# A change to a kernel

A Trainium2 kernel in Tile. Each change is traced through the code before it is run; then its result is given, and at the end why.

## The inputs

From the reference program:

~~~python
D_MODEL = 1024
BATCH = 1
SEQ = 1024
DEPTH = 1
CTX_LEN = 256
GRID_W = 64
CHUNK = 64
EPS = 1e-6
GLA_HEADS = 4
GLA_DK = 64
GLA_DV = 128
GLA_INNER = GLA_HEADS * GLA_DV
GLA_RANK = 16
GLA_GATE_NORM = 16.0
SSD_HEADS = 8
SSD_P = 64
SSD_N = 64
SSD_GROUPS = 2
SSD_INNER = SSD_HEADS * SSD_P
SSD_CONV_DIM = SSD_INNER + 2 * SSD_GROUPS * SSD_N
CONV_K = 3
D_MIX = GLA_INNER + SSD_INNER
D_FF = -(-8 * D_MODEL // (3 * 256)) * 256
PROJ_SIZES = (GLA_HEADS * GLA_DK, GLA_HEADS * GLA_DK, GLA_INNER, GLA_INNER, 2 * GLA_RANK,
              SSD_INNER, SSD_CONV_DIM, 2 * SSD_HEADS)
D_IN_PROJ = sum(PROJ_SIZES)
PROJ_SPLITS = tuple(int(s) for s in np.cumsum(PROJ_SIZES)[:-1])
kernel_name = "hybrid_gla_ssd_prefix_dit_layer"
~~~

The reference program's inputs, by name, type and shape:

~~~text
x: float32 [1, 1024, 1024]
c: float32 [1, 1024]
ctx: float32 [1, 256, 1024]
c_ctx: float32 [1024]
w_mod: float32 [1, 1024, 6144]
b_mod: float32 [1, 6144]
norm_mix_pre: float32 [1, 1024]
norm_mix_post: float32 [1, 1024]
norm_ffn_pre: float32 [1, 1024]
norm_ffn_post: float32 [1, 1024]
w_in: float32 [1, 1024, 2864]
conv_w: float32 [1, 3, 3, 768]
conv_b: float32 [1, 768]
gla_wg_f: float32 [1, 16, 256]
gla_bg_f: float32 [1, 256]
gla_wg_b: float32 [1, 16, 256]
gla_bg_b: float32 [1, 256]
gla_norm: float32 [1, 128]
a_log_f: float32 [1, 8]
a_log_b: float32 [1, 8]
dt_bias_f: float32 [1, 8]
dt_bias_b: float32 [1, 8]
d_skip: float32 [1, 8]
ssd_norm: float32 [1, 512]
w_out: float32 [1, 1024, 1024]
w_gate: float32 [1, 1024, 2816]
w_up: float32 [1, 1024, 2816]
w_down: float32 [1, 2816, 1024]
~~~

## The kernel

This version passes the check below. Parts that the changes do not touch are left out, as marked.

~~~python
from contextlib import ExitStack
import concourse.bass as bass
import concourse.tile as tile
from concourse import mybir
from concourse.masks import make_identity
from concourse._compat import with_exitstack
F16 = mybir.dt.float16
F32 = mybir.dt.float32
I32 = mybir.dt.int32
U8 = mybir.dt.uint8
AF = mybir.ActivationFunctionType
ALU = mybir.AluOpType
MUL, ADD, SUB = ALU.mult, ALU.add, ALU.subtract
P = 128
D = 1024
KT = D // P
T = 1024
TC = 256
NC_CTX = TC // P
NL = T // P
NCH = NC_CTX + NL
TT = T + TC
GW = 64
GR = T // GW
FF = 2816
NF = FF // P
EPS = 1e-6
O_Q, O_K, O_V, O_R, O_LR, O_Z, O_X, O_DT = 0, 256, 512, 1024, 1536, 1568, 2080, 2848
SW = 512.0
# ... lines 30 to 36 stand in the diff
    ctx: ExitStack,
    tc: tile.TileContext,
    x, c, ctxin, c_ctx, w_mod, b_mod, norm_mix_pre, norm_mix_post, norm_ffn_pre, norm_ffn_post,
    w_in, conv_w, conv_b, gla_wg_f, gla_bg_f, gla_wg_b, gla_bg_b, gla_norm,
    a_log_f, a_log_b, dt_bias_f, dt_bias_b, d_skip, ssd_norm, w_out, w_gate, w_up, w_down,
    out, dbg=None,
):
    nc = tc.nc
    V, S, G, PE = nc.vector, nc.scalar, nc.gpsimd, nc.tensor
    x, ctxin, out = x[0], ctxin[0], out[0]
    w_mod, w_in, w_out, w_gate, w_up, w_down = (
        w_mod[0], w_in[0], w_out[0], w_gate[0], w_up[0], w_down[0])
    def rows(ap, n=None):
        return ap.rearrange("(r p) -> r p", p=P)
    cons = ctx.enter_context(tc.tile_pool(name="cons", bufs=1))
    sm = ctx.enter_context(tc.tile_pool(name="sm", bufs=2))
    es_wp = ExitStack()
    wp = es_wp.enter_context(tc.tile_pool(name="wp", bufs=1))
    ar = ctx.enter_context(tc.tile_pool(name="ar", bufs=1, side="right"))
    es_mc = ExitStack()
    mc = es_mc.enter_context(tc.tile_pool(name="mc", bufs=1))
    es_tmp = ExitStack()
    tmp0 = es_tmp.enter_context(tc.tile_pool(name="tmp0", bufs=1))
    pp = ctx.enter_context(tc.tile_pool(name="pp", bufs=8, space=bass.MemoryType.PSUM))
    LN_EXP = "natural_log_exp_and_others"
    nst = [3]
    def psum(shape=(P, 512), dtype=F32, name="ps"):
        return pp.tile(list(shape), dtype, tag="ps", bufs=6, name=name)
    def psum_f(name="pf"):
        return pp.tile([P, 512], F32, tag="pf", bufs=2, name=name)
    ident = cons.tile([P, P], F32, name="ident")
    make_identity(nc, ident)
    ident16 = cons.tile([P, P], F16, name="ident16")
# ... lines 70 to 83 stand in the diff
    G.iota(xj, [[0, 64]], base=0, channel_multiplier=1)
    V.tensor_tensor(xi, xi, xj, ALU.bitwise_xor)
    V.tensor_scalar(xi, xi, 63, None, ALU.bitwise_and)
    lmask = {}
# ... lines 88 to 93 stand in the diff
    vsc = tmp0.tile([16, P], F32, name="vsc")
    nc.sync.dma_start(vsc[0:8, :], rows(c[0]))
    nc.sync.dma_start(vsc[8:16, :], rows(c_ctx))
    col = dict(bm=0, gp=48, gf=56, cb=64, bgf=70, bgb=72, sn=74, gn=78)
    nrow = 79
    vcol = cons.tile([P, nrow], F32, name="vcol")
    cwcol = cons.tile([P, 54], F32, name="cwcol")
    ncol = cons.tile([P, 5], F32, name="ncol")
    sc = cons.tile([P, KT], F32, name="sc")
    sc32 = tmp0.tile([P, KT, 32], F32, name="sc32")
    V.memset(sc32, 0.0)
    sel = tmp0.tile([P, 2], F32, name="sel")
# ... lines 106 to 108 left out
    pt = psum()
    PE.transpose(pt[:, :16], vsc, ident[:16, :16])
# ... lines 111 to 114 left out
    def vc(nm, i, n=1):
        return vcol[:, col[nm] + i:col[nm] + i + n]
    def vec_cols():
        pt = psum()
        PE.transpose(pt[:, :nrow], vs1[:nrow, :], ident[:nrow, :nrow])
        V.tensor_copy(vcol, pt[:, :nrow])
        pt = psum()
        PE.transpose(pt[:, :54], vs2, ident[:54, :54])
# ... lines 123 to 126 left out
    def rstd_act(ss, n, inv_n, name):
        v = sm.tile([P, n], F32, name=f"rv_{name}", tag=f"rv{n}")
        y = sm.tile([P, n], F32, name=f"ry_{name}", tag=f"ry{n}")
        t = sm.tile([P, n], F32, name=f"rt_{name}", tag=f"rt{n}")
        S.activation(y, ss, AF.Ln, scale=inv_n, bias=epsc)
        V.tensor_scalar(v, ss, inv_n, EPS, MUL, ADD)
        S.activation(y, y, AF.Exp, scale=-0.5)
# ... lines 134 to 143 left out
    def split_w(st, nk, ncol, name):
        w = wp.tile([P, 2, nk, ncol], F16, tag="whl", bufs=4, name=f"w_{name}")
        S.activation(w[:, 0], st, AF.Copy, scale=SW)
        V.scalar_tensor_tensor(w[:, 1], st, SW, w[:, 0], MUL, SUB)
        return w
    def mm3(ps, lh, ll, rh, rl, start, stop, on=False):
        PE.matmul(ps, lh, rh, start=start, stop=False, skip_group_check=on)
        PE.matmul(ps, lh, rl, start=False, stop=False, skip_group_check=on)
        PE.matmul(ps, ll, rh, start=False, stop=stop, skip_group_check=on)
    oT = [None] * KT
    hl = [ar.tile([P, 2, T], F16, tag="hA", bufs=8, name=f"hl{k}") for k in range(KT)]
    hcs = [ar.tile([P, 2, 4, TC], F16, tag="hC", bufs=2, name=f"hc{k}") for k in range(2)]
    hc = [hcs[k // 4][:, :, k % 4, :] for k in range(KT)]
    def proj_tok(w, cols, t, ps):
        for wt, k0, nk in w:
            for kk in range(nk):
                k = k0 + kk
                src, o = (hc[k], t * P) if t < NC_CTX else (hl[k], (t - NC_CTX) * P)
# ... lines 162 to 174 left out
    class Feeder:
        def __init__(self):
            self.todo, self.ready, self.cur, self.done, self.owed = [], [], None, set(), 0.0
        def add(self, name, load, work):
            self.todo.append((name, load, work))
        def _preload(self):
            if self.todo and not self.ready:
                name, load, work = self.todo.pop(0)
                self.ready.append((name, work(load())))
        def step(self):
            if self.cur is None:
# ... lines 186 to 188 left out
                self.cur = self.ready.pop()
# ... lines 190 to 196 left out
        def fill(self, us):
# ... lines 198 to 210 left out
    def tok_unit(dst, c0, tiles, name):
        def work(w):
            for t in tiles:
# ... lines 214 to 217 left out
                else:
                    S.activation(dst(t), ps[:, :256], AF.Copy, scale=INV)
                yield 2.6
        F.add(name, lambda: load_tok(c0, name), work)
    def ch_unit(dst, c0, chunks, scale, name):
        def work(w):
            for o0, n in chunks:
                ps = psum_f()
                proj_ch(w, o0, n, ps)
                S.activation(dst()[:, o0:o0 + n], ps[:, :n], AF.Copy, scale=scale)
# ... lines 228 to 232 left out
    def mod_load(j, between=lambda: None):
        for piece in (1, 0):
            wm = tmp0.tile([P, KT, 256], F32, tag="wm", bufs=4, name=f"wm{piece}_{j}")
# ... lines 236 to 239 left out
    def mod_mm(j, piece):
        wm = wms.pop((j, piece))
        ps = psum_f()
        for kk in range(2):
            for q in range(4):
                PE.matmul(ps[32 * q:32 * q + 32, :256], sc32[:, 4 * kk + q, :], wm[:, 4 * kk + q, :],
                          start=(kk == 0), stop=(kk == 1))
        mr = tmp0.tile([P, 256], F32, tag="mr", bufs=2, name="mr")
        tc.keep_in_program_order(S.copy(mr, ps[:, :256]))
        pms[j, piece] = mr
    def mod_fin(j, piece):
        mr = pms.pop((j, piece))
        ps = psum_f()
        for i in range(2):
            PE.matmul(ps[:, 2 * i:2 * i + 2], mr[:, i * P:(i + 1) * P], sel, start=True, stop=True)
        for i in range(2):
            k = 2 * j + i
            if piece:
                t = sm.tile([P, 2], F32, tag="mt", name="mt")
# ... lines 259 to 262 left out
    def load_x(t):
        xt = tmp0.tile([P, D], F32, tag="x", bufs=8, name=f"x{t}")
        src = ctxin[t * P:(t + 1) * P, :] if t < NC_CTX else x[(t - NC_CTX) * P:(t - NC_CTX + 1) * P, :]
        nc.sync.dma_start(xt, src)
        return xt
    def norm_x(xts, dve=()):
        n = len(xts)
        ss = sm.tile([P, n], F32, tag="ssx", name="ssx")
        for i, xt in enumerate(xts):
            jk = tmp0.tile([P, D], F16, tag="jk", bufs=2, name="jk")
# ... lines 273 to 276 left out
        rs = rstd_act(ss, n, 1.0 / D, "x")
        for i, xt in enumerate(xts):
            V.tensor_scalar(xt, xt, rs[:, i:i + 1], None, MUL)
    def mod_split(dst, src, k, s, w, eng):
        hf = tmp0.tile([P, 512], F32, tag="hf", bufs=4, name="hf")
        V.tensor_scalar(hf[:, :w], src, a8[:, k, s:s + 1], b8[:, k, s:s + 1], MUL, ADD)
        S.copy(dst[:, 0], hf[:, :w])
        eng.tensor_tensor(dst[:, 1], hf[:, :w], dst[:, 0], SUB)
    vq = []
    vs1 = tmp0.tile([80, P], F32, name="vs1")
    vs2 = tmp0.tile([54, P], F32, name="vs2")
    for nm, ap, n in (("bm", b_mod[0], 48), ("gp", norm_mix_pre[0], 8),
                      ("gf", norm_ffn_pre[0], 8), ("cb", conv_b[0], 6), ("bgf", gla_bg_f[0], 2),
                      ("bgb", gla_bg_b[0], 2), ("sn", ssd_norm[0], 4), ("gn", gla_norm[0], 1)):
        vq.append(lambda nm=nm, ap=ap, n=n: nc.sync.dma_start(vs1[col[nm]:col[nm] + n, :], rows(ap)))
    vq.append(lambda: nc.sync.dma_start(vs2, conv_w[0].rearrange("a b (m p) -> (a b m) p", p=P)))
    def vnext(n=1):
        for _ in range(n):
            if vq:
                vq.pop(0)()
# ... lines 297 to 305 left out
    xT = [ar.tile([P, T], F32, tag="oS" if k < 4 else "oG", bufs=4, name=f"xT{k}") for k in range(KT)]
    def x_T(k, g, pool):
        ps = pool()
        for i in range(4):
            t = 2 + 4 * g + i
            PE.transpose(ps[:, i * P:(i + 1) * P], xl[t][:, k * P:(k + 1) * P], ident)
        (V.tensor_copy if k % 2 else S.copy)(xT[k][:, g * 512:g * 512 + 512], ps)
# ... lines 313 to 318 left out
    for k in range(KT):
        x_T(k, 0, psum)
    x_T(0, 1, psum)
    x_T(1, 1, psum)
# ... lines 323 to 328 left out
    accs = {(m, i): psum(name=f"cx{m}_{i}") for m in (4, 5, 0) for i in range(2)}
    def proj0(k, ms, halves=(0, 1)):
        for m in ms:
            for i in halves:
                o = slice(i * 512, i * 512 + 512)
                mm3(accs[m, i], wx[m][:, 0, k, :], wx[m][:, 1, k, :], hl[k][:, 0, o], hl[k][:, 1, o],
                    k == 0, k == KT - 1)
    def split_x(k, i, eng):
        o = slice(i * 512, i * 512 + 512)
        mod_split(hl[k][:, :, o], xT[k][:, o], k, 0, 512, eng)
# ... lines 339 to 342 left out
    split_x(1, 0, G)
    wx[0] = split_w(wst[0], KT, P, "x0")
    split_x(1, 1, G)
# ... lines 346 to 349 left out
    for j in range(4):
# ... lines 351 to 355 left out
        for k in (2 * j, 2 * j + 1):
            for i in range(2):
                if j:
                    split_x(k, i, G if k % 2 else V)
# ... lines 360 to 371 left out
    for m in (4, 5, 0):
        xin[m] = ar.tile([P, T], F32, tag="oG", bufs=4, name=f"xin{m}")
        for i in range(2):
            tc.keep_in_program_order(S.activation(xin[m][:, i * 512:(i + 1) * 512], accs[m, i], AF.Copy, scale=INV))
    def conv_lat(m, w, i):
        if i == 0:
            xin[m] = ar.tile([P, T], F32, tag="oG", bufs=4, name=f"xin{m}")
        ps = proj_ch(w, *(LAT0, LAT1)[i], psum_f())
        S.activation(xin[m][:, i * 512:(i + 1) * 512], ps, AF.Copy, scale=INV)
    def taps(m, ag=False):
        acc = ar.tile([P, T], F32, tag="oS" if m in (0, 4, 5) else "oG", bufs=4, name=f"acc{m}")
# ... lines 383 to 394 left out
        def tap_ag(t9):
            cw = cwcol[:, t9 * 6 + m:t9 * 6 + m + 1]
            if t9 == 4:
                S.activation(acc, xin[m], AF.Copy, scale=cw)
# ... lines 399 to 402 left out
            tm = ssd.tile([P, T], F32, tag="zg", bufs=2, name="tm")
            S.activation(tm, xin[m], AF.Copy, scale=cw)
            tr = tm.rearrange("p (r c) -> p r c", c=GW)
            G.tensor_tensor(acr[:, r0:r1, q0:q1], acr[:, r0:r1, q0:q1], tr[:, r0 + dr:r1 + dr, q0 + dc:q1 + dc], ADD)
# ... lines 407 to 409 left out
    def conv_ctx(m, w):
        xc = ssd.tile([P, TC], F32, tag="xc", bufs=2, name=f"xc{m}")
        ps = proj_ch(w, *CTX, psum_f())
        S.activation(xc, ps[:, :256], AF.Copy, scale=INV)
        xcs[m] = xc
    def taps_ctx(m):
        xc = xcs[m]
        ac = ssd.tile([P, TC], F32, tag="ac", bufs=2, name=f"ac{m}")
# ... lines 418 to 421 left out
    def conv_silu(m, acc, ac):
        dst = bmc if m == 4 else cmc if m == 5 else acc
        S.activation(dst, acc, AF.Silu, bias=vc("cb", m))
        if ac is not None:
            S.activation(ac, ac, AF.Silu, bias=vc("cb", m))
        return dst
    def conv_T(dst, ac, tok):
        for t0, t1 in ((0, 2), (2, 6), (6, 10)):
            ps = psum()
            for t in range(t0, t1):
                src = ac[:, t * P:(t + 1) * P] if t < 2 else dst[:, (t - 2) * P:(t - 1) * P]
                PE.transpose(ps[:, (t - t0) * P:(t - t0 + 1) * P], src, ident)
            S.copy(tok[:, t0:t1, :], ps[:, :(t1 - t0) * P].rearrange("p (t c) -> p t c", c=P))
    def decays():
        for t0, t1 in ((0, 8), (8, 10)):
            ps = psum((P, 1024), F16)
            for t in range(t0, t1):
                PE.transpose(ps[:96, (t - t0) * P:(t - t0 + 1) * P], lrt[:, t, :], ident16)
            S.copy(LRT[:, t0 * P:t1 * P], ps[:96, :(t1 - t0) * P])
        pcs = psum()
        pc = pcs[:, :480].rearrange("p (a d n h) -> p a d n h", a=3, d=2, h=8)
        for d, (i_nm, e_nm) in enumerate((("le", "gt"), ("ge", "lt"))):
            PE.matmul(pcs[:, 80 * d:80 * d + 80], tri[i_nm], av80[:, d], start=True, stop=True)
            PE.matmul(pcs[:, 160 + 80 * d:240 + 80 * d], tri[e_nm], av80[:, d], start=True, stop=True)
            PE.matmul(pcs[:, 320 + 80 * d:400 + 80 * d], ones, av80[:, d], start=True, stop=True)
        S.activation(ecum, pc[:, 0], AF.Exp)
        S.activation(wdec, pc[:, 1], AF.Exp)
        for g in range(2):
            hg = slice(4 * g, 4 * g + 4)
            S.activation(etg[0:64, g], pc[0:64, 2, 0, 0:9, hg], AF.Exp)
# ... lines 452 to 457 stand in the diff
    def q4(ap):
        return ap.rearrange("p (h q) -> p h q", q=64)
    def merge_T(kdst, half, src4, nrm):
        ps = psum()
        for i in range(4):
            PE.transpose(ps[:, i * P:(i + 1) * P], src4[i], ident)
        o = slice(half * 512, half * 512 + 512)
        S.activation(oT[kdst][:, 0, o], ps, AF.Copy, scale=nrm)
        V.scalar_tensor_tensor(oT[kdst][:, 1, o], ps, nrm, oT[kdst][:, 0, o], MUL, SUB)
    wx[1] = load_ch(O_X + P, "x1")
    for i in range(2):
# ... lines 469 to 475 left out
    w48 = wp.tile([P, 2, KT, 48], F16, tag="whl", bufs=4, name="w48")
    S.activation(w48[:, 0], st48, AF.Copy, scale=SW)
    V.scalar_tensor_tensor(w48[:, 1], st48, SW, w48[:, 0], MUL, SUB)
    for k2 in range(KT // 2):
        ps = psum_f()
        for kk in range(2):
            for i in range(2):
                PE.transpose(ps[:, kk * 256 + i * P:kk * 256 + i * P + P],
                             xc_[i][:, (2 * k2 + kk) * P:(2 * k2 + kk + 1) * P], ident)
        for kk in range(2):
            k = 2 * k2 + kk
            mod_split(hc[k], ps[:, kk * 256:kk * 256 + 256], k, 1, TC, G if k % 2 else V)
    es_tmp.close()
    feat_es = ExitStack()
    feat = feat_es.enter_context(tc.tile_pool(name="feat", bufs=1))
    dr = ctx.enter_context(tc.tile_pool(name="dr", bufs=1, space=bass.MemoryType.DRAM))
# ... lines 492 to 501 stand in the diff
    LRT = feat.tile([96, TT], F16, name="LRT")
    ps48 = psum()
    p48 = ps48[:, :480].rearrange("p (t c) -> p t c", c=48)
    for t in list(range(2, 10)) + [0, 1]:
        for k in range(KT):
            src, o = (hc[k], t * P) if t < NC_CTX else (hl[k], (t - NC_CTX) * P)
            mm3(p48[:, t, :], src[:, 0, o:o + P], src[:, 1, o:o + P], w48[:, 0, k, :], w48[:, 1, k, :],
                k == 0, k == KT - 1)
    conv_ctx(4, wx[4])
    conv_ctx(0, wx[0])
    dt = feat.tile([P, 2, NCH, 8], F32, name="dt")
    av = feat.tile([P, 2, NCH, 8], F32, name="av")
    av80 = av.rearrange("p d n h -> p d (n h)")
    brow = cons.tile([P, 2, 8], F32, name="brow")
    arow = cons.tile([P, 2, 8], F32, name="arow")
    for d, (bi, al) in enumerate(((dt_bias_f, a_log_f), (dt_bias_b, a_log_b))):
        nc.sync.dma_start(brow[:, d, :], bi.to_broadcast((P, 8)))
        nc.sync.dma_start(arow[:, d, :], al.to_broadcast((P, 8)))
    dskr = cons.tile([P, 8], F32, name="dskr")
    nc.sync.dma_start(dskr, d_skip.to_broadcast((P, 8)))
    e1 = ssd.tile([P, 2, NCH, 8], F32, tag="ti", bufs=2, name="sp1")
    e2 = ssd.tile([P, 2, NCH, 8], F32, tag="ti", bufs=2, name="sp2")
    e3 = ssd.tile([P, 2, NCH, 8], F32, tag="E", bufs=2, name="sp3")
    tc.keep_in_program_order(S.preload_act_table_set(LN_EXP))
    tc.keep_in_program_order(S.activation(arow, arow, AF.Exp))
    for d in range(2):
        V.scalar_tensor_tensor(dt[:, d], p48[:, :, 32 + 8 * d:40 + 8 * d], INV,
# ... lines 529 to 536 stand in the diff
    V.tensor_copy(lrt[:, :, 64:96], lrt[:, :, 0:32])
    V.tensor_scalar(e2, e1, 2.0, None, ADD)
    V.reciprocal(e2, e2)
    V.tensor_tensor(e1, e1, e2, MUL)
    V.tensor_tensor(e2, e1, e1, MUL)
    V.tensor_scalar(e3, e2, 2.0 / 15.0, 2.0 / 13.0, MUL, ADD)
    for m in (11, 9, 7, 5, 3, 1):
        V.tensor_tensor(e3, e3, e2, MUL)
        V.tensor_scalar(e3, e3, 2.0 / m, None, ADD)
    V.tensor_tensor(e3, e3, e1, MUL)
# ... lines 547 to 558 stand in the diff
        a()
        b()
    ac4 = taps_ctx(4)
    conv_silu(4, acc4, ac4)
    conv_T(bmc, ac4, bmt)
    for a, b in zip(tp[4:], tp5[4:]):
        a()
        b()
    conv_ctx(1, wx[1])
    ac0 = taps_ctx(0)
    conv_silu(0, acc0, ac0)
    for i in range(2):
        conv_lat(2, wx[2], i)
    wx[3] = load_ch(O_X + 3 * P, "x3")
    conv_ctx(2, wx[2])
    acc1, tp = taps(1)
    for t_ in tp:
# ... lines 576 to 581 stand in the diff
    xs = [None, None]
    xsl = [None, None]
    zg = [[], []]
    def new_xs(g):
        xs[g] = ssd.tile([P, NCH, 256], F32, tag="xs", bufs=1, name=f"xs{g}")
    def xs_split(g):
        xsl[g] = ssd.tile([P, 2, NL, 256], F16, tag="xsl", bufs=1, name=f"xsl{g}")
    def xs_part(g, i):
        o = slice(2 * i, 2 * i + 2)
        tc.keep_in_program_order(S.copy(xsl[g][:, 0, o], xs[g][:, 2 + 2 * i:4 + 2 * i]))
        G.tensor_tensor(xsl[g][:, 1, o], xs[g][:, 2 + 2 * i:4 + 2 * i], xsl[g][:, 0, o], SUB)
    def z_unit(g):
        def dst(t):
            i = t - NC_CTX
            if i // 4 == len(zg[g]):
                zg[g].append(ssd.tile([P, 4, 256], F32, tag="zg", bufs=2, name=f"zg{g}"))
            return zg[g][i // 4][:, i % 4, :]
        tok_unit(dst, O_Z + 256 * g, range(2, 10), f"z{g}")
    def z_silu(g):
        for z in zg[g]:
            tc.keep_in_program_order(S.activation(z, z, AF.Silu))
    qT, kT = [None, None], [None, None]
    def qk_units(p):
        def kd():
            if kT[p] is None:
                kT[p] = feat.tile([P, TT], F32, tag="kT", bufs=1, name=f"kT{p}")
            return kT[p]
        def qd():
            if qT[p] is None:
                qT[p] = feat.tile([P, T], F32, tag="qT", bufs=1, name=f"qT{p}")
# ... lines 612 to 621 left out
    conv_T(acc0, ac0, xs[0][:, :, 0:P])
# ... lines 623 to 625 left out
    F.fill(FILLS[4])
    conv_T(acc1, ac1, xs[0][:, :, P:256])
    xs_split(0)
    def ssd_states(g, fl):
        hg = slice(4 * g, 4 * g + 4)
        st = ssd.tile([P, 9, 256], F32, tag="st", bufs=1, name=f"st{g}")
        for n in range(9):
            ps = psum()
            for d in range(2):
                t = ORD[d][n]
                xw = ssd.tile([P, 4, 64], F32, tag="xw", bufs=3, name="xw")
                (G if d else V).tensor_tensor(xw, q4(xs[g][:, t, :]), wdec[:, d, t, hg, None].to_broadcast((P, 4, 64)),
                                              MUL)
                PE.matmul(ps[64 * d:64 * d + 64, :256], bmt[:, t, 64 * g:64 * g + 64], xw, start=True, stop=True)
            if n == 0:
                V.tensor_copy(st[:, 0, :], ps[:, :256])
            else:
                V.tensor_tensor(q4(st[:, n, :]), q4(st[:, n - 1, :]),
                                etg[:, g, n, :, None].to_broadcast((P, 4, 64)), MUL)
                V.tensor_tensor(st[:, n, :], st[:, n, :], ps[:, :256], ADD)
            if 5 <= n < 5 + 4:
                xs_part(g, n - 5)
            F.fill(fl)
        return st
# ... lines 650 to 688 stand in the diff
            Gt[ci] = Eh
        def outputs(ci):
            t = ci + NC_CTX
# ... lines 692 to 714 stand in the diff
            zz = zg[g][ci // 4][:, ci % 4, :]
            V.tensor_tensor(zz, zz, ti[:, 1], MUL)
            S.activation(dk, zz, AF.Square, accum_out=ssy[:, ci:ci + 1])
        def norm(half):
# ... lines 719 to 725 stand in the diff
                if half == 0:
# ... lines 727 to 742 stand in the diff
                weights(ci + 1)
            finish(ci, *o)
            side(ci)
            if ci == 3:
                norm(0)
            if ci == 5:
                merge(0)
        norm(1)
        return lambda: merge(1)
    qk_units(0)
    z_unit(1)
# ... lines 754 to 760 left out
    def side0(i):
        for _ in range(3):
            if sidew:
                sidew.pop(0)()
    tc.keep_in_program_order(S.preload_act_table_set(LN_EXP))
    last = ssd_chunks(0, st0, FILLS[2], side0)
    F.fill(FILLS[5])
    last()
    while sidew:
        sidew.pop(0)()
# ... lines 771 to 774 left out
    def r_unit(p):
        def dst(t):
# ... lines 777 to 779 left out
            return rg[p][(t - NC_CTX) // 4][:, (t - NC_CTX) % 4, :]
# ... lines 781 to 786 left out
    def r1_unit():
        def work(w):
            for t in range(2, 10):
                ps = psum_f()
                proj_tok(w, 256, t, ps)
                st = ssd.tile([P, 256], F32, tag="xc", bufs=2, name="r1s")
                S.activation(st, ps[:, :256], AF.Copy, scale=INV)
# ... lines 794 to 798 left out
    F.fill(FILLS[6])
    conv_T(acc2, acs[2], xs[1][:, :, 0:P])
    conv_T(acc3, acs[3], xs[1][:, :, P:256])
# ... lines 802 to 807 left out
    F.fill(FILLS[7])
# ... lines 809 to 813 left out
    def mod_steps(piece, acc):
        def step(k):
            st = wp.tile([P, D], F32, tag="wst", bufs=nst[0], name="wmst")
            nc.sync.dma_start(st, w_mod[k * P:(k + 1) * P, piece * D:(piece + 1) * D])
            if k == 0:
                acc.append(ar.tile([P, D], F32, tag="hC", bufs=2, name=f"macc{piece}"))
# ... lines 820 to 825 left out
    def mod_row(piece, norm, acc):
        nr = wp.tile([P, D], F32, tag="wst", bufs=nst[0], name="nr")
        br = wp.tile([P, D], F32, tag="wst", bufs=nst[0], name="br")
        nc.sync.dma_start(nr, norm.to_broadcast((P, D)))
        nc.sync.dma_start(br, b_mod[:, piece * D:(piece + 1) * D].to_broadcast((P, D)))
        for hf_ in range(2):
            o = slice(hf_ * 512, hf_ * 512 + 512)
            ps = psum()
            PE.matmul(ps, ones, acc[0][:, o], start=True, stop=True)
# ... lines 835 to 838 left out
    def mod_col(piece, acc):
        ps = psum()
        for k in range(KT):
            PE.matmul(ps[:, k:k + 1], acc[0][:, k * P:(k + 1) * P], ones[:, 0:1], start=True, stop=True)
# ... lines 843 to 850 left out
    def load_wo(k):
        st = wp.tile([P, D], F32, tag="wst", bufs=nst[0], name="wost")
        nc.sync.dma_start(st, w_out[k * P:(k + 1) * P, :])
        w = ar.tile([P, 2, D], F16, tag="hA", bufs=8, name=f"wo{k}")
        S.activation(w[:, 0], st, AF.Copy, scale=SW)
        V.scalar_tensor_tensor(w[:, 1], st, SW, w[:, 0], MUL, SUB)
        wo.append(w)
# ... lines 858 to 862 left out
    def side(n, lst=side_work):
        for _ in range(n):
            if lst:
                lst.pop(0)()
    es_gla = ExitStack()
    gla = es_gla.enter_context(tc.tile_pool(name="gla", bufs=1))
# ... lines 869 to 873 left out
    W96 = gla.tile([96, 2, 256], F16, name="W96")
    V.tensor_scalar(W96, wg32, SW, None, MUL)
    V.scalar_tensor_tensor(W96[64:96], wg32[64:96], SW, W96[64:96], MUL, SUB)
    LEVELS = (64, 32, 16, 8, 4, 2, 1, 0)
    cums = {}
    def gates(p):
        cum = cums[p] = []
        for d in range(2):
            gt = gla.tile([P, TT], F32, tag="kh", bufs=2, name="gt")
            bcol = vc("bgf" if d == 0 else "bgb", p)
            b4 = sm.tile([P, 1], F32, tag="b4", name="b4")
            V.tensor_scalar(b4, bcol, 1.0 / INV, None, MUL)
            nb = sm.tile([P, 1], F32, name="nb")
            V.tensor_scalar(nb, bcol, -1.0, None, MUL)
            cm = gla.tile([P, TT], F32, tag=f"cum{d}", bufs=1, name=f"cum{d}")
            for o0, n in (LAT0, LAT1, CTX):
                ps = psum()
                PE.matmul(ps[:, :n], W96[:, d, p * P:(p + 1) * P], LRT[:, o0:o0 + n], start=True, stop=True)
                m = cm[:, o0:o0 + n]
                V.tensor_scalar(m, ps[:, :n], b4, 0.0, ADD, ALU.min)
                V.scalar_tensor_tensor(gt[:, o0:o0 + n], m, -2.0, ps[:, :n], MUL, ADD)
            S.activation(gt, gt, AF.Exp, scale=-INV, bias=nb)
            S.activation(gt, gt, AF.Ln, bias=1.0)
            V.scalar_tensor_tensor(gt, cm, INV, gt, MUL, SUB)
            if d == 0:
                V.tensor_tensor_scan(cm, rmask, gt, 0.0, MUL, ADD)
            else:
                V.tensor_tensor_scan(cm[:, ::-1], rmask, gt[:, ::-1], 0.0, MUL, ADD)
            cum.append(cm)
            F.fill(FILLS[9])
    def gla_pair(p, after_levels):
        v = gla.tile([P, NCH, 256], F32, tag="v", bufs=1, name=f"v{p}")
# ... lines 906 to 910 left out
        F.fill(FILLS[8])
# ... lines 912 to 918 left out
        def khat(d):
# ... lines 920 to 922 left out
            V.tensor_tensor(ch3(kh), tot.to_broadcast((P, NCH, P)), c3, SUB)
            S.activation(kh, kh, AF.Exp, scale=1.0 / 16)
            G.tensor_tensor(kh, kh, kT[p], MUL)
            et = sm.tile([P, NCH], F32, tag=f"et{d}", name="et")
            S.activation(et, tot.rearrange("p n o -> p (n o)"), AF.Exp, scale=1.0 / 16)
            kts.append(kh)
            ets.append(et)
        def states(d):
            kh, et = kts[d], ets[d]
            kht = gla.tile([P, NCH, P], F32, tag="kht", bufs=1, name="kht")
            for t0, t1 in ((0, 4), (4, 8), (8, 10)):
                ps = psum()
                for t in range(t0, t1):
                    PE.transpose(ps[:, (t - t0) * P:(t - t0 + 1) * P], kh[:, t * P:(t + 1) * P], ident)
                S.copy(kht[:, t0:t1, :], ps[:, :(t1 - t0) * P].rearrange("p (t c) -> p t c", c=P))
            F.fill(FILLS[10])
            F.need(f"v{p}")
            st = gla.tile([P, NL, P], F32, tag=f"St{d}", bufs=1, name=f"St{d}")
            order = ORD[d]
            prev = None
            for n0 in range(0, 9, 4):
                grp = order[n0:n0 + 4]
                ps = psum()
                for i, t in enumerate(grp):
                    for hh in range(2):
                        PE.matmul(ps[64 * hh:64 * hh + 64, i * P:(i + 1) * P], kht[:, t, 64 * hh:64 * hh + 64],
                                  v[:, t, hh * P:(hh + 1) * P], start=True, stop=True)
                for i, t in enumerate(grp):
                    u = ps[:, i * P:(i + 1) * P]
                    if prev is None:
                        dst = sm.tile([P, P], F32, tag="gs0", name="gs0")
                        V.tensor_copy(dst, u)
                    else:
                        nxt = t - NC_CTX + (1 if d == 0 else -1)
                        if t == order[1]:
                            nxt = 0 if d == 0 else NL - 1
# ... lines 959 to 961 left out
            St.append(st)
        qp, kp = qT[p], kT[p][:, TC:]
        At = [gla.tile([P, NL, P], F32, tag="At", bufs=2, name=f"At{hh}") for hh in range(2)]
        Ad = [gla.tile([P, NL, 64], F32, tag="Ad", bufs=2, name=f"Ad{hh}") for hh in range(2)]
        ops = {}
        def operands(li):
            lv = LEVELS[li]
            if li % 2:
                eq = ar.tile([P, T], F32, tag="oG", bufs=4, name="eq")
                ek = ar.tile([P, T], F32, tag="oG", bufs=4, name="ek") if lv else None
            else:
                eq = gla.tile([P, T], F32, tag="eq", bufs=2, name="eq")
                ek = gla.tile([P, T], F32, tag="eq", bufs=2, name="ek")
            if lv == 0:
                S.activation(eq, qp, AF.Copy, scale=2.0)
                ops[li] = eq, kp
                return
            nb = T // (2 * lv)
# ... lines 980 to 983 left out
            fm = bf[:, :, 0, lv - 1:lv].to_broadcast((P, nb, lv))
            bm_ = bb[:, :, 1, 0:1].to_broadcast((P, nb, lv))
            V.tensor_tensor(e4[:, :, 0], bb[:, :, 0], bm_, SUB)
            V.tensor_tensor(e4[:, :, 1], bf[:, :, 1], fm, SUB)
            G.tensor_tensor(k4[:, :, 0], fm, bf[:, :, 0], SUB)
            G.tensor_tensor(k4[:, :, 1], bm_, bb[:, :, 1], SUB)
            S.activation(eq, eq, AF.Exp, scale=1.0 / 16)
            S.activation(ek, ek, AF.Exp, scale=1.0 / 16)
            V.tensor_tensor(eq, eq, qp, MUL)
            (V if p == 0 and li == 0 else G).tensor_tensor(ek, ek, kp, MUL)
            ops[li] = eq, ek
        def products(li):
            eq, ek = ops.pop(li)
            out_ = [psum().rearrange("p (c i) -> p c i", c=NL) for _ in range(2)]
            for ci in range(NL):
                for hh in range(2):
                    hs = slice(64 * hh, 64 * hh + 64)
                    for b in range(2):
                        j0 = ci * P + 64 * b
                        i0 = ci * P + 64 * (b ^ (LEVELS[li] == 64))
                        PE.matmul(out_[hh][64 * b:64 * b + 64, ci, :], ek[hs, j0:j0 + 64], eq[hs, i0:i0 + 64],
                                  start=True, stop=True)
            return out_
        def place(li, prods):
            lv = LEVELS[li]
            for hh in range(2):
                if lv == 64:
                    for b in range(2):
                        o = slice(64 * b, 64 * b + 64)
                        S.copy(At[hh][o, :, 64 - 64 * b:128 - 64 * b], prods[hh][o])
                elif lv == 32:
                    S.copy(Ad[hh], prods[hh])
                else:
                    V.copy_predicated(Ad[hh], lmask[max(1, 2 * lv)][:, None, :].to_broadcast((P, NL, 64)), prods[hh])
                if lv == 0:
                    for b in range(2):
                        o = slice(64 * b, 64 * b + 64)
                        (S.copy if b else G.tensor_copy)(At[hh][o, :, o], Ad[hh][o])
        operands(0)
        khat(0)
        F.fill(FILLS[11])
        operands(1)
        extra = {0: lambda: khat(1), 2: lambda: states(0), 4: lambda: states(1)}
        for li in range(len(LEVELS)):
# ... lines 1028 to 1031 left out
            F.fill(FILLS[12])
# ... lines 1033 to 1040 left out
        for d in range(2):
            e = gla.tile([P, T], F32, tag="eq", bufs=2, name="qe")
            S.activation(e, cum[d][:, TC:], AF.Exp, scale=1.0 / 16)
            (V if d == 0 else G).tensor_tensor(e, e, qp, MUL)
            qe.append(e)
# ... lines 1046 to 1049 left out
        for hh in range(2):
            oT[2 * p + hh] = ar.tile([P, 2, T], F16, tag="oG", bufs=4, name=f"oT{2 * p + hh}")
        ssg = sm.tile([P, 2, NL], F32, tag="ssg", name="ssg")
        def outputs(hh, i):
            hs = slice(64 * hh, 64 * hh + 64)
            ps = psum()
            p4 = ps.rearrange("p (c q) -> p c q", c=4)
            for cc in range(4):
                ci = 4 * i + cc
                cs = slice(ci * P, (ci + 1) * P)
                PE.matmul(p4[:, cc, :], At[hh][:, ci, :], v[:, ci + NC_CTX, hh * P:(hh + 1) * P],
                          start=True, stop=False)
                PE.matmul(p4[:, cc, :], qe[0][hs, cs], St[0][hs, ci, :], start=False, stop=False)
                PE.matmul(p4[:, cc, :], qe[1][hs, cs], St[1][hs, ci, :], start=False, stop=True)
            for cc in range(4):
                jk = sm.tile([P, P], F32, tag="jkg", bufs=1, name="jkg")
# ... lines 1066 to 1068 left out
            rs = rstd_act(ssg[:, hh, 4 * i:4 * i + 4], 4, 1.0 / P, "g")
            V.tensor_tensor(rr, rr, rs[:, :, None].to_broadcast((P, 4, P)), MUL)
# ... lines 1071 to 1074 left out
        for n, (hh, i) in enumerate(todo):
            outputs(hh, i)
            if p == 0:
                F.fill(FILLS[13])
            else:
                out_mm(n // 2, n % 2, (0, 6), psum_f() if n < 2 else psum())
# ... lines 1081 to 1083 left out
        if p == 0:
            F.fill(FILLS[14])
# ... lines 1086 to 1093 left out
    def out_mm(t, dh, ks, ps=None):
        if ps is not None:
            ops_[t, dh] = ps
        o = slice(t * P, (t + 1) * P)
        od = slice(dh * 512, dh * 512 + 512)
# ... lines 1099 to 1113 left out
    x2d = [dr.tile([P, D], F32, name=f"x2d{t}") for t in range(NL)]
# ... lines 1115 to 1118 left out
    B11, B21, B22 = (p_h2.tile([P, 4, 2, 512], F16, name=n) for n in ("B11", "B21", "B22"))
# ... lines 1120 to 1123 left out
    def out_tile(t):
        x2 = p_t2.tile([P, D], F32, tag="x2", bufs=4, name="x2")
        nc.sync.dma_start(x2, x[t * P:(t + 1) * P, :])
        ss = sm.tile([P, 2], F32, tag="sso", name="sso")
        jk = sm.tile([P, D], F16, tag="sg", bufs=2, name="jk2")
        pss = []
        for dh in range(2):
            od = slice(dh * 512, dh * 512 + 512)
            if t > 1:
                out_mm(t, dh, (0, KT), psum())
            ps = ops_.pop((t, dh))
            S.activation(jk[:, od], ps, AF.Square, scale=INV, accum_out=ss[:, dh:dh + 1])
            pss.append(ps)
        s1 = sm.tile([P, 1], F32, tag="s1", name="s1")
        V.tensor_tensor(s1, ss[:, 0:1], ss[:, 1:2], ADD)
        rs = rstd_act(s1, 1, 1.0 / D, "o")
        V.tensor_scalar(s1, rs, INV, None, MUL)
        for dh in range(2):
            od = slice(dh * 512, dh * 512 + 512)
            y = ft("y")
            V.scalar_tensor_tensor(y, pss[dh], s1, m2r[0][:, od], MUL, MUL)
            (G if dh and t < 6 else V).tensor_tensor(x2[:, od], x2[:, od], y, ADD)
        s2 = sm.tile([P, 1], F32, tag="s2", name="s2")
        S.activation(jk, x2, AF.Square, accum_out=s2)
        nc.sync.dma_start(x2d[t], x2)
        rs = rstd_act(s2, 1, 1.0 / D, "o2")
        xt = p_t2.tile([P, D], F32, tag="xn2", bufs=4, name="xn2")
        S.activation(xt, x2, AF.Copy, scale=rs)
        xn[t] = xt
    hf0 = [p_t2.tile([P, 512], F32, name=f"hf0_{k}") for k in range(KT)]
    def h2_T(k, half, hf, act):
        ps = psum()
# ... lines 1156 to 1227 left out
    def prod(ps, key, n, start=True):
# ... lines 1229 to 1414 left out
    def pass1(s):
# ... lines 1416 to 1420 left out
        a1, a2 = a_split(hidf[fa][:, 0]), a_split(hidf[fb][:, 0])
# ... lines 1422 to 1448 left out
    X = [psum() for _ in range(4)]
# ... lines 1450 to 1473 left out
    def gain(t, dh, c, eng, ot=None, c0=0):
        n = c.shape[-1]
        jk = sm.tile([P, 512], F32, tag="sg", bufs=2, name="jkf")
# ... lines 1477 to 1482 left out
    def last(t, ots, a=0):
        s1 = sm.tile([P, 1], F32, tag="s1", name="s1f")
        V.tensor_tensor(s1, ssf[:, t, a:a + 1], ssf[:, t, 1:2], ADD)
        rs = rstd_act(s1, 1, 1.0 / D, "f")
# ... lines 1487 to 1520 left out
def kernel(**inputs):
# ... lines 1522 to 1528 left out
    for name in _INS:
        a = _np.ascontiguousarray(inputs[name])
        arrays[f"in_{name}_dram"] = a
        args.append(nc.dram_tensor(f"in_{name}_dram", a.shape, _mybir.dt.from_np(a.dtype), kind="ExternalInput").ap())
    for i, (shape, dtype) in enumerate(_OUTS):
        dt = _mybir.dt.from_np(_np.dtype(dtype))
        args.append(nc.dram_tensor(f"out_{i}_dram", shape, dt, kind="ExternalOutput").ap())
# ... lines 1536 to 1540 left out
~~~

## The check

Each version is built for the chip and then run in the instruction-level simulator with its race detector on. The run must end, and the outputs must be finite and agree with the reference within bounds. A version can fail by a data race, a semaphore race, a deadlock, NaN or inf, wrong values, a read of memory that it has not written, or a refusal by the build. The simulator fills memory that was never written with NaN and refuses most reads of bytes that still belong to an earlier tile. Tile gives a tile its slot at its first write; tiles of one tag take their slots in the order in which the code first writes them, while other ready work may be reordered; a deadlock over slots is found when the kernel is built.

## Change 1, to the kernel above

~~~diff
--- before.py
+++ after.py
@@ -30,7 +30,7 @@
 SH = 8.0
 SHID = 4.0
 INV = 1.0 / (SW * SH)
-SA = 256.0
+SL = 2048.0
 FILLS = (2, 1.0, 3.2, 2.5, 4.6, 3.4, 8, 8.0, 0.5, 4.6, 4, 5.0, 2.7, 3.4, 4.0)
 @with_exitstack
 def dit_layer_kernel(
@@ -70,14 +70,6 @@
     G.tensor_copy(ident16, ident)
     ones = cons.tile([P, P], F32, name="ones")
     G.memset(ones, 1.0)
-    tri, tri16 = {}, {}
-    for nm, op, cm, pat in (("le", ALU.is_ge, -1, 1), ("lt", ALU.is_gt, -1, 1),
-                            ("ge", ALU.is_ge, 1, -1), ("gt", ALU.is_gt, 1, -1)):
-        tri[nm] = mc.tile([P, P], F32, name=f"tri_{nm}")
-        G.affine_select(out=tri[nm], in_=ones, compare_op=op, fill=0.0, base=0,
-                        pattern=[[pat, P]], channel_multiplier=cm)
-        tri16[nm] = mc.tile([P, P], F16, name=f"tri16_{nm}")
-        G.tensor_copy(tri16[nm], tri[nm])
     xi = tmp0.tile([P, 64], I32, name="xi")
     xj = tmp0.tile([P, 64], I32, name="xj")
     G.iota(xi, [[1, 64]], base=0, channel_multiplier=0)
@@ -88,6 +80,32 @@
     for w in (32, 16, 8, 4, 2, 1):
         lmask[w] = mc.tile([P, 64], U8, name=f"lm{w}")
         V.tensor_scalar(lmask[w], xi, float(w), None, ALU.is_lt)
+    xp = tmp0.tile([P, 1], I32, name="xp")
+    xb = tmp0.tile([P, 1], I32, name="xb")
+    G.iota(xp, [[0, 1]], base=0, channel_multiplier=1)
+    pcol = mc.tile([P, 16], F32, name="pcol")
+    isF, isG, cF, cs_, c1_ = [pcol[:, i:i + 1] for i in range(5)]
+    hF = [pcol[:, 8 + h:9 + h] for h in range(4)]
+    hG = [pcol[:, 12 + h:13 + h] for h in range(4)]
+    V.tensor_scalar(xb, xp, 16, None, ALU.bitwise_and)
+    V.tensor_scalar(isF, xb, 0.0, None, ALU.is_equal)
+    V.tensor_scalar(isG, xb, 16.0, None, ALU.is_equal)
+    V.tensor_scalar(xb, xp, 12, None, ALU.bitwise_and)
+    V.tensor_scalar(cs_, xb, 0.0, None, ALU.is_equal)
+    for s in (4.0, 8.0):
+        V.tensor_scalar(c1_, xb, s, None, ALU.is_equal)
+        V.scalar_tensor_tensor(cs_, c1_, 1.0 / SL, cs_, MUL, ADD)
+    V.tensor_tensor(cF, cs_, isF, MUL)
+    V.tensor_scalar(xb, xp, 3, None, ALU.bitwise_and)
+    for h in range(4):
+        V.tensor_scalar(c1_, xb, float(h), None, ALU.is_equal)
+        V.tensor_tensor(hF[h], c1_, isF, MUL)
+        V.tensor_tensor(hG[h], c1_, isG, MUL)
+        V.tensor_tensor(hG[h], hG[h], cs_, MUL)
+    gind = mc.tile([P, 2], F32, name="gind")
+    V.tensor_scalar(xb, xp, 64, None, ALU.bitwise_and)
+    for g in range(2):
+        V.tensor_scalar(gind[:, g:g + 1], xb, 64.0 * g, None, ALU.is_equal)
     rmask = mc.tile([P, TT], F16, name="rmask")
     V.memset(rmask, 1.0)
     V.memset(rmask.rearrange("p (n l) -> p n l", l=P)[:, :, 0:1], 0.0)
@@ -452,6 +470,39 @@
             S.activation(etg[64:128, g, 0:2], pc[64:128, 2, 1, 1::-1, hg], AF.Exp)
             S.activation(etg[64:128, g, 2:9], pc[64:128, 2, 1, 9:2:-1, hg], AF.Exp)
         V.tensor_tensor(wdec, wdec, dt, MUL)
+    def decay_factors():
+        pcc = psum()[:, :128].rearrange("p (d n g h) -> p d n g h", d=2, n=NL, g=2)
+        for d in range(2):
+            PE.matmul(pcc[:, d], tric[d], e1[:, d, NC_CTX:], start=True, stop=True)
+        X = ssd.tile([P, NL, 2, 2, 2, 4], F32, tag="Eh", bufs=2, name="X")
+        rX = ssd.tile([P, 64, 4], F32, tag="Eh", bufs=2, name="rX")
+        A = ssd.tile([P, 64, 4, 4], F16, tag="ti", bufs=2, name="A")
+        for d in range(2):
+            V.tensor_copy(X[:, :, :, d, 0], pcc[:, d])
+            V.tensor_tensor(X[:, :, :, d, 1], lnd[:, d].rearrange("p n (g h) -> p n g h", g=2), X[:, :, :, d, 0], SUB)
+        x64 = X.rearrange("p n g d y h -> p (n g d y) h")
+        V.memset(A[:, :, 3], 0.0)
+        S.copy(A[:, :, 0], x64)
+        V.tensor_tensor(rX, x64, A[:, :, 0], SUB)
+        S.activation(A[:, :, 1], rX, AF.Copy, scale=SL)
+        V.scalar_tensor_tensor(A[:, :, 2], rX, SL, A[:, :, 1], MUL, SUB)
+        a2 = A.rearrange("p (n q) s h -> p n (q s h)", n=NL)
+        pT = psum((P, T), F16)
+        for n in range(NL):
+            PE.transpose(pT[:, n * P:(n + 1) * P], a2[:, n], ident16)
+        S.activation(Lw, pT, AF.Identity, scale=isG, bias=cF)
+        for h in range(4):
+            S.activation(Rr[:, :, h], pT.rearrange("p (n i) -> p n i", i=P), AF.Identity, scale=hF[h], bias=hG[h])
+    def skip_factors():
+        pr = ssd.tile([P, T], F32, tag="zg", bufs=2, name="pr")
+        V.tensor_tensor(pr, bmc, cmc, MUL)
+        pcb = psum()[:, :16].rearrange("p (n g) -> p n g", g=2)
+        for n in range(NL):
+            PE.matmul(pcb[:, n], pr[:, n * P:(n + 1) * P], gind, start=True, stop=True)
+        for g in range(2):
+            hg = slice(4 * g, 4 * g + 4)
+            V.tensor_tensor(dco[:, :, hg], dt[:, 1, NC_CTX:, hg], pcb[:, :, g:g + 1].to_broadcast((P, NL, 4)), MUL)
+        V.tensor_tensor(dco, dco, dskr[:, None, :].to_broadcast((P, NL, 8)), ADD)
     ORD = ([0, 1] + list(range(2, 9)), [1, 0] + list(range(9, 2, -1)))
     def ch3(ap):
         return ap.rearrange("p (n l) -> p n l", l=P)
@@ -492,10 +543,25 @@
     r1d = dr.tile([T, 256], F32, name="r1d")
     es_ssd = ExitStack()
     ssd = es_ssd.enter_context(tc.tile_pool(name="ssd", bufs=1))
+    trs = ssd.tile([P, NCH, 256], F32, tag="xs", bufs=1, name="trs")
+    tri = {}
+    for i, (nm, op, cm, pat) in enumerate((("le", ALU.is_ge, -1, 1), ("lt", ALU.is_gt, -1, 1),
+                                           ("ge", ALU.is_ge, 1, -1), ("gt", ALU.is_gt, 1, -1))):
+        tri[nm] = trs[:, i, :P]
+        G.affine_select(out=tri[nm], in_=ones, compare_op=op, fill=0.0, base=0,
+                        pattern=[[pat, P]], channel_multiplier=cm)
+    below = ssd.tile([P, P], U8, name="below")
+    G.tensor_copy(below, tri["gt"])
+    tric = [trs[:, 4 + d, :P] for d in range(2)]
+    V.tensor_scalar(tric[0], tri["le"], tri["le"][:, 63:64], None, SUB)
+    V.tensor_scalar(tric[1], tri["ge"], tri["ge"][:, 64:65], None, SUB)
     bmt = ssd.tile([P, NCH, P], F32, name="bmt")
     bmc = ssd.tile([P, T], F32, name="bmc")
     cmc = ssd.tile([P, T], F32, name="cmc")
     cmd = ar.tile([P, T], F32, tag="oS", bufs=4, name="cmd")
+    Lw = ssd.tile([P, T], F16, name="Lw")
+    Rr = ssd.tile([P, NL, 4, P], F16, name="Rr")
+    dco = ssd.tile([P, NL, 8], F32, name="dco")
     ecum = feat.tile([P, 2, NCH, 8], F32, name="ecum")
     wdec = feat.tile([P, 2, NCH, 8], F32, name="wdec")
     etg = feat.tile([P, 2, 9, 4], F32, name="etg")
@@ -529,8 +595,8 @@
                                brow[:, d, None, :].to_broadcast((P, NCH, 8)), MUL, ADD)
     S.activation(e1, dt, AF.Abs)
     S.activation(e1, e1, AF.Exp, scale=-1.0)
-    lrf = ssd.tile([P, NCH, 32], F32, tag="M", bufs=2, name="lrf")
-    lrt = ssd.tile([P, NCH, 96], F16, tag="M", bufs=2, name="lrt")
+    lrf = ssd.tile([P, NCH, 32], F32, tag="Eh", bufs=2, name="lrf")
+    lrt = ssd.tile([P, NCH, 96], F16, tag="Eh", bufs=2, name="lrt")
     V.tensor_scalar(lrf, p48[:, :, 0:32], SH * INV, None, MUL)
     V.tensor_copy(lrt[:, :, 0:32], lrf)
     V.tensor_tensor(lrt[:, :, 32:64], lrf, lrt[:, :, 0:32], SUB)
@@ -547,12 +613,17 @@
     V.scalar_tensor_tensor(dt, dt, 0.0, e3, ALU.max, ADD)
     for d in range(2):
         V.scalar_tensor_tensor(av[:, d], dt[:, d], -1.0, arow[:, d, None, :].to_broadcast((P, NCH, 8)), MUL, MUL)
-    a16 = feat.tile([P, 2, 2, NCH, 8], F16, name="a16")
-    V.tensor_scalar(e1, av, -250.0, SA, ALU.max, MUL)
-    V.tensor_copy(a16[:, 0], e1)
-    V.tensor_tensor(a16[:, 1], e1, a16[:, 0], SUB)
+    lnd = ssd.tile([P, 2, NL, 8], F32, tag="E", bufs=2, name="lnd")
+    dtl = dt[:, :, NC_CTX:]
+    V.tensor_scalar(lnd, dtl, 1e-37, None, ALU.max)
+    S.activation(lnd, lnd, AF.Ln)
+    S.activation(e2[:, :, 0:NL], lnd, AF.Exp, scale=-1.0)
+    V.tensor_tensor(e2[:, :, 0:NL], e2[:, :, 0:NL], dtl, MUL)
+    V.scalar_tensor_tensor(lnd, e2[:, :, 0:NL], -1.0, lnd, ADD, ADD)
+    V.tensor_scalar(e1, av, -250.0, None, ALU.max)
     wx[2] = load_ch(O_X + 2 * P, "x2")
     decays()
+    decay_factors()
     acc0, tp = taps(0)
     acc5, tp5 = taps(5, True)
     for a, b in zip(tp[:4], tp5[:4]):
@@ -576,6 +647,7 @@
         t_()
     ac1 = taps_ctx(1)
     conv_silu(5, acc5, None)
+    skip_factors()
     nc.sync.dma_start(cmd[64:128], cmc[0:64])
     nc.sync.dma_start(cmd[0:64], cmc[64:128])
     conv_silu(1, acc1, ac1)
@@ -650,39 +722,22 @@
     def ssd_chunks(g, st, fl, side):
         hg = slice(4 * g, 4 * g + 4)
         ssy = sm.tile([P, NL], F32, tag="ssy", name="ssy")
-        Rt, Et, Gt = {}, {}, {}
-        def build_r(ci):
-            t = ci + NC_CTX
-            for d, (nm, eng) in enumerate((("le", V), ("ge", G))):
-                for hq in range(2):
-                    r = ssd.tile([P, 4, P], F16, tag=f"R{d}{hq}", bufs=1, name="R")
-                    eng.tensor_tensor(r, tri16[nm][:, None, :].to_broadcast((P, 4, P)),
-                                      a16[:, hq, d, t, hg, None].to_broadcast((P, 4, P)), MUL)
-                    Rt[ci, d, hq] = r
+        Et, Gt = {}, {}
         def scores(ci):
-            t = ci + NC_CTX
             cs = slice(ci * P, (ci + 1) * P)
-            pg, pd = psum(), psum()
+            pg, pd, pb = psum(), psum(), psum()
+            for d, ps in enumerate((pd, pb)):
+                o = slice(64 * g + 32 * d, 64 * g + 32 * d + 32)
+                PE.matmul(ps, Lw[o, cs], Rr[o, ci].rearrange("r h i -> r (h i)"), start=True, stop=True)
             PE.matmul(pg[:, :P], bmc[64 * g:64 * g + 64, cs], cmc[64 * g:64 * g + 64, cs], start=True, stop=True)
-            n = 0
-            for d, nm in enumerate(("gt", "lt")):
-                for hq in range(2):
-                    PE.matmul(pd, tri16[nm], Rt.pop((ci, d, hq)), start=(n == 0), stop=(n == 3))
-                    n += 1
+            pd, pb = [ps.rearrange("p (h i) -> p h i", i=P) for ps in (pd, pb)]
+            V.copy_predicated(pd, below[:, None, :].to_broadcast((P, 4, P)), pb)
             E = ssd.tile([P, 4, P], F32, tag="E", bufs=2, name="E")
-            S.activation(E, pd.rearrange("p (h i) -> p h i", i=P), AF.Exp, scale=1.0 / SA)
-            M = ssd.tile([P, 4, P], F32, tag="M", bufs=2, name="M")
-            M2 = sm.tile([P, 4, P], F32, tag="sg", bufs=2, name="M2")
-            for h in range(4):
-                S.activation(M[:, h, :], tri["le"], AF.Copy, scale=dt[:, 0, t, 4 * g + h:4 * g + h + 1])
-            for h in range(4):
-                S.activation(M2[:, h, :], tri["ge"], AF.Copy, scale=dt[:, 1, t, 4 * g + h:4 * g + h + 1])
-            G.tensor_tensor(M, M, M2, ADD)
-            Et[ci] = E, M, pg
+            S.activation(E, pd, AF.Exp)
+            Et[ci] = E, pg
         def weights(ci):
-            E, M, pg = Et.pop(ci)
+            E, pg = Et.pop(ci)
             V.tensor_tensor(E, E, pg[:, None, :P].to_broadcast((P, 4, P)), MUL)
-            V.tensor_tensor(E, E, M, MUL)
             Eh = ssd.tile([P, 2, 4, P], F16, tag="Eh", bufs=2, name="Eh")
             S.copy(Eh[:, 0], E)
             V.tensor_tensor(Eh[:, 1], E, Eh[:, 0], SUB)
@@ -692,23 +747,21 @@
             cs = slice(ci * P, (ci + 1) * P)
             Eh = Gt.pop(ci)
             ti = ssd.tile([P, 2, 256], F32, tag="ti", bufs=2, name="ti")
-            pis = []
+            pi = psum().rearrange("p (d q) -> p d q", d=2)
             for d, cmx in enumerate((cmc, cmd) if g == 0 else (cmd, cmc)):
-                pi = psum()
-                PE.matmul(pi[:, :256], cmx[64 * d:64 * d + 64, cs],
+                PE.matmul(pi[:, d], cmx[64 * d:64 * d + 64, cs],
                           st[64 * d:64 * d + 64, (ci + 1) if d == 0 else (8 - ci), :], start=True, stop=True)
-                pis.append(pi)
             py = psum()
             for h in range(4):
                 hs = slice(64 * h, 64 * h + 64)
                 mm3(py[:, hs], Eh[:, 0, h, :], Eh[:, 1, h, :], xsl[g][:, 0, ci, hs], xsl[g][:, 1, ci, hs], True, True)
             dk = ssd.tile([P, 256], F32, tag="dk", bufs=2, name="dk")
-            G.tensor_tensor(q4(dk), q4(xs[g][:, t, :]), dskr[:, hg, None].to_broadcast((P, 4, 64)), MUL)
-            return ti, pis, py, dk
-        def finish(ci, ti, pis, py, dk):
+            G.tensor_tensor(q4(dk), q4(xs[g][:, t, :]), dco[:, ci, hg, None].to_broadcast((P, 4, 64)), MUL)
+            return ti, pi, py, dk
+        def finish(ci, ti, pi, py, dk):
             t = ci + NC_CTX
-            for d in range(2):
-                V.tensor_tensor(q4(ti[:, d]), q4(pis[d][:, :256]), ecum[:, d, t, hg, None].to_broadcast((P, 4, 64)), MUL)
+            V.tensor_tensor(ti.rearrange("p d (h q) -> p d h q", q=64), pi.rearrange("p d (h q) -> p d h q", q=64),
+                            ecum[:, :, t, hg, None].to_broadcast((P, 2, 4, 64)), MUL)
             G.tensor_tensor(dk, dk, ti[:, 0], ADD)
             V.tensor_tensor(ti[:, 1], ti[:, 1], py[:, :256], ADD)
             V.tensor_tensor(ti[:, 1], ti[:, 1], dk, ADD)
@@ -719,7 +772,7 @@
             rs = rstd_act(ssy[:, 4 * half:4 * half + 4], 4, 1.0 / 256, f"y{half}")
             for i in range(4):
                 zz = zg[g][half][:, i, :]
-                V.tensor_scalar(zz, zz, rs[:, i:i + 1], None, MUL)
+                S.activation(zz, zz, AF.Copy, scale=rs[:, i:i + 1])
         def merge(half):
             for kk in range(2):
                 kd = 4 + 2 * g + kk
@@ -727,16 +780,12 @@
                     oT[kd] = ar.tile([P, 2, T], F16, tag="oS", bufs=4, name=f"oT{kd}")
                 merge_T(kd, half, [zg[g][half][:, i, kk * P:(kk + 1) * P] for i in range(4)],
                         ncol[:, 2 * g + kk:2 * g + kk + 1])
-        build_r(0)
         scores(0)
-        build_r(1)
         F.fill(fl)
         weights(0)
         for ci in range(NL):
             if ci + 1 < NL:
                 scores(ci + 1)
-            if ci + 2 < NL:
-                build_r(ci + 2)
             F.fill(fl)
             o = outputs(ci)
             if ci + 1 < NL:
~~~

### Trace

**Step 1. The diff, hunk by hunk.**
- Constants: `SA` goes, `SL = 2048.0` comes.
- `tri`/`tri16` leave pool `mc`. `pcol` [P,16], `gind` [P,2] enter `mc`; `xp`, `xb` enter `tmp0`.
- New `decay_factors` (tags `Eh`, `ti`, three PSUM views) and `skip_factors` (tag `zg`).
- `trs` (tag `xs`, bufs 1) holds `tri` and `tric`; `below`, `Lw`, `Rr`, `dco` are added.
- `lrf`/`lrt` move from tag `M` to `Eh`.
- `a16` goes; `lnd` (tag `E`) comes; `e1` becomes the clamped `av`.
- `skip_factors()` follows `conv_silu(5, ...)`.
- `scores` uses `pg, pd, pb`; `M` and `R` go. `outputs` merges two `pis` banks into one `pi`; `norm` scaling moves to ScalarE.

**Step 2. Selector columns.** Row index of `a2` is (q s h), q = (g d y): bit 6 is g, bit 5 d, bit 4 y, bits 3-2 s, bits 1-0 h. `isF` tests bit 4 clear, `isG` bit 4 set. `cs_` is 1 at s=0, 1/2048 at s=1 and 2, 0 at s=3. `hF[3]` is column 11 and `hG[3]` is column 15, inside 16. All are written by VectorE before their use.

**Step 3. Does the factored product give the old exponent?** `Lw` rows hold `cs_` for y=0 and G for y=1. `Rr[..h]` holds F for y=0 and `cs_` for y=1, zero for other heads. Over 32 rows the product is F(i)+G(j), with G = ln dt(j) − F(j). `tric[0]` is `le` minus column 63, so F(i) is the sum to i less the sum to 63; the offset cancels. The old exponent, j < k ≤ i, is the same. `tric[1]` uses column 64 for the backward side. The value agrees.

**Step 4. Can fp16 overflow?** |F| is at most 64·250 = 16000, below 65504. The residual is at most 4, times 2048 is 8192. 1/2048 is exact in fp16. `1e-37` clamps the log near −85, and `Exp` with scale −1 gives about 1e37, finite. No infinity follows.

**Step 5. Diagonal.** `below` is `gt`, j > i, so the diagonal keeps forward dt. Previously it also carried dt backward times B·C. `skip_factors` computes `dt[:, 1] * pcb + dskr`, with `pcb` the B·C of the same token per group, and `dk` multiplies by `dco`. The missing term is restored.

**Step 6. Wrong-triangle values.** `V.copy_predicated(pd, below..., pb)` precedes `Exp`; forward entries below the diagonal could be large positive, but are replaced first. There is one PSUM data input, an SBUF mask and an fp32 PSUM output. By the Trainium skill's PSUM page, VectorE may take one PSUM tensor input and write 4-byte dtypes there, so the operands fit.

**Step 7. Tag `Eh`.** Order: `lrf`, `lrt`, `X`, `rX`, then `Eh`. `X` needs `lrf`, last read by the `SUB` into `lrt[:, :, 32:64]`. `rX` needs `lrt`, last read in `decays()`, which is written earlier. No cycle.

**Step 8. Tags `ti`, `E`, `xs`, `zg`.** `A` needs a slot of `e1`/`e2`. The `pcc` matmuls read `e1` without needing `A`, and `e2` finished earlier. `lnd` takes the second `E` slot and is read before `E` tiles. `trs` is last read by the `tric` matmuls; `xs0` is first written by the later `conv_T`. `pr` reads `bmc` and `cmc` after their Silu writes. None waits on a later tile.

**Step 9. Shapes.** `pcc[:, d]` is [P,8,2,4] against `e1[:, d, NC_CTX:]` [P,8,8]: 64 columns each, dimensions differ. The Trainium skill does not say whether the builder compares more than the count; open, and no fault is shown. The merged `finish` multiply has three free dimensions [2,4,64], as does the `ecum` activation. `pT` is 1024 fp16, 2048 bytes, one bank.

**Step 10. Space.** In `ssd`, `M` (2·2048) and `R` (4·1024) free 8192 bytes; `Lw` 2048, `Rr` 8192, `dco` 256, `below` 128 add 10624: plus 2432. `mc` loses 3072 and gains under 100; `feat` loses 640. The three together shrink.

**Step 11. PSUM slots.** `scores` takes three and `outputs` two. `pd`/`pb` free after `Exp`/copy, independently of `pi`. Six slots suffice.

**Step 12. Row tiles in `scores`.** For g=0, d=0 reads rows 0-31 and d=1 rows 32-63, but they write different tiles, `pd` and `pb`. `pg` is a third. No bank is shared there.

**Step 13. Row tiles in `outputs`.** Do the two inter-chunk products share a bank? `pi = psum().rearrange("p (d q) -> p d q", d=2)` is one 2 KiB tile. At ci=0, g=0: d=0 reads `cmc[0:64, 0:128]` and `st[0:64, 1, :]` into columns 0-255. d=1 reads `cmd[64:128, 0:128]` and `st[64:128, 8, :]` into columns 256-511. Both write all 128 partitions, hence all four quadrants of one bank. Row tiles are 0-63 and 64-127 of one tiling mode, issued back to back. The removed code called `pi = psum()` inside the loop, a bank each.

Does queue order close it? The Trainium skill's PSUM page says different row tiles may not access one bank at the same time and software must synchronise them; two such writes raise the collision, even at disjoint columns. Its TensorE page says different row groups run concurrently, starting about 4 ns apart. Tile gives two TensorE instructions queue order only, excepting exactly this case from its bank safety. No printed wait stands between them. The conflict recurs at ci=4 and ci=7 and for g=1, where `cmd`/`cmc` swap but rows stay 64d.

**Step 14. Is the sharing found elsewhere?** In GLA `products`, `out_[hh]` gives each 64-row half its own tile. GLA `outputs` keeps one `hs` per `ps`, so its half-row products stay in one row tile. `py` matmuls use all 128 rows. The new `pi` is the only printed pair of opposite halves in one bank.

**Step 15. Weighing.** The arithmetic, slots and space hold. The standing fault is `pi`: two concurrent row tiles into one bank, first met at ci=0 of `ssd_chunks(0, ...)`. The forecast is a PSUM bank conflict, reported as a data race. The doubt is whether the check models concurrency between row tiles; the shape in step 9 is a smaller one.

Verdict before the run: it fails with a data race (chance of passing: 36 in 100).

### Result

The version failed with a data race.

~~~text
PsumBankConflict: PSUM bank conflict (core 0): PE WRITE(ps_2085) and the earlier PE WRITE(ps_2085) both use PSUM bank 1, partitions 0-31, and nothing orders them: the earlier instruction is PE instruction #2050 and engine PE is only synchronized with PE instructions through #1995. PSUM collision: two Tensor Engine matmuls from different row tiles (stationary operands at SBUF partitions 0 and 64, tiling mode 64x128) write the same PSUM bank quadrant (partitions 0-127 and 0-127) without ordering. The PE array runs different row tiles of one tiling mode concurrently; on trn2 this is NRT error 1004 (PSUM_COLLISION) at 4 or more fp32 columns per matmul and silently wrong sums at 1-2 columns.
Prior Instruction I-2086 :  PE Matmult wait:S[DVE_49]>=300 out=[dt.float32@ps_2085_set:[[512, 128], [1, 256]]] in=[dt.float32@st0_1747_set+256:[[2304, 64], [1, 256]], dt.float32@cmc_940_set:[[1024, 64], [1, 128]]] start_tensor_calc=True stop_tensor_calc=True tile_size=(64, 128) tile_position=(0, 0)  update:S[PE_49]++1
Current Instruction I-2087 :  PE Matmult wait:S[DMAHW4_49]>=96 out=[dt.float32@ps_2085_set+256:[[512, 128], [1, 256]]] in=[dt.float32@st0_1747_set+149504:[[2304, 64], [1, 256]], dt.float32@cmd_941_set+65536:[[1024, 64], [1, 128]]] start_tensor_calc=True stop_tensor_calc=True tile_size=(64, 128) tile_position=(64, 0)  update:S[PE_49]++1
~~~

## Trying a fix

Step 13 found this fault: ps_2085 is `pi` in `outputs`. I-2086 (`cmc`, tile_position (0, 0)) and I-2087 (`cmd`, (64, 0)) write its halves in bank 1 unordered. Each direction needs its own PSUM tile, and `finish` must read both.

~~~diff
--- before.py
+++ after.py
@@ -748,7 +748,7 @@
             Eh = Gt.pop(ci)
             ti = ssd.tile([P, 2, 256], F32, tag="ti", bufs=2, name="ti")
-            pi = psum().rearrange("p (d q) -> p d q", d=2)
+            pi = [psum() for _ in range(2)]
             for d, cmx in enumerate((cmc, cmd) if g == 0 else (cmd, cmc)):
-                PE.matmul(pi[:, d], cmx[64 * d:64 * d + 64, cs],
+                PE.matmul(pi[d][:, :256], cmx[64 * d:64 * d + 64, cs],
                           st[64 * d:64 * d + 64, (ci + 1) if d == 0 else (8 - ci), :], start=True, stop=True)
             py = psum()
@@ -761,6 +761,6 @@
         def finish(ci, ti, pi, py, dk):
             t = ci + NC_CTX
-            V.tensor_tensor(ti.rearrange("p d (h q) -> p d h q", q=64), pi.rearrange("p d (h q) -> p d h q", q=64),
-                            ecum[:, :, t, hg, None].to_broadcast((P, 2, 4, 64)), MUL)
+            for d in range(2):
+                V.tensor_tensor(q4(ti[:, d]), q4(pi[d][:, :256]), ecum[:, d, t, hg, None].to_broadcast((P, 4, 64)), MUL)
             G.tensor_tensor(dk, dk, ti[:, 0], ADD)
             V.tensor_tensor(ti[:, 1], ti[:, 1], py[:, :256], ADD)
~~~

Two live tiles never share a bank, so the opposite row halves no longer meet. `scores` takes three `ps` slots and `outputs` now three, exactly the six there are; `pd` and `pb` free after the copy and `Exp`, and `pg` in `weights`, so no slot cycle appears. SBUF space is unchanged. The factored decay values and later phases were not yet compared when the run stopped, which is the main remaining risk. Chance of passing: 86 in 100.

The patched version passed the check.

The run confirms that separate tiles end the conflict and that three `ps` slots in `scores` plus three in `outputs` fit the six; it was not run on a chip. The values also agree with the reference, which closes the forecast's remaining risk within the check. The patch cures the fault and needs no wait between the two products. It gives up the shared bank and the merged multiply in `finish`. Step 14's search leaves no other printed place to mend.

## Why change 1 failed

The deciding rule is on the Trainium skill's PSUM page: different row tiles of one tiling mode must not write one bank × quadrant unsynchronised, disjoint columns included. Before the change, `pi = psum()` inside the loop gave each direction its own live bank, so queue order was enough.

A chip would be harmed too: the PSUM page measured error 1004 at 4 or more fp32 columns, and here each product writes 256.

The trace in hindsight. The forecast was right. Step 13 decided it: same bank, rows 0-63 against 64-127, no wait.

Step 1 is false where it gives `decay_factors` "three PSUM views": that function takes two, `pcc` and `pT`; the third, `pcb`, belongs to `skip_factors`. Nothing later rests on it.

The result settles step 15's doubt whether row-tile concurrency is checked. It also settles step 9's doubt over `pcc[:, d]` against `e1`: the build accepted it, and the patched version keeps it. The merged multiply in `finish` did not get a result of its own and is gone from the patched version.

To carry over. When a change packs several small matmul outputs into one PSUM tile, compare the start partitions of their stationary operands: partial-row operands at different row tiles of one tiling mode that write the same bank × quadrant need separate banks, a wait or an explicit drain, even with disjoint columns.
